# A change to a kernel

A Trainium2 kernel in Tile. Each change is traced through the code before it is run; then its result is given, and at the end why.

## The inputs

From the reference program:

~~~python
D_MODEL = 1024
BATCH = 1
SEQ = 1024
DEPTH = 1
ROPE_THETA = 10000.0
RMS_EPS = 1e-6
NEG_INF = -1e30
MLA_HEADS = 8
MLA_Q_RANK = 256
MLA_KV_RANK = 128
MLA_NOPE_DIM = 64
MLA_ROPE_DIM = 32
MLA_V_DIM = 64
MLA_QK_DIM = MLA_NOPE_DIM + MLA_ROPE_DIM
MLA_WIDTH = MLA_HEADS * MLA_V_DIM
Q_BLOCK = 128
DIL_CONFIGS = ((128, 1), (512, 4), (2048, 16))
DIL_GROUPS = len(DIL_CONFIGS)
DIL_HEADS_PER_GROUP = 8
DIL_HEAD_DIM = 64
DIL_HEADS = DIL_GROUPS * DIL_HEADS_PER_GROUP
DIL_QKV_WIDTH = DIL_HEADS * DIL_HEAD_DIM
DIL_WIDTH = DIL_HEADS_PER_GROUP * DIL_HEAD_DIM
IN_SPLITS = (MLA_Q_RANK, MLA_KV_RANK, MLA_ROPE_DIM, MLA_WIDTH,
             DIL_QKV_WIDTH, DIL_QKV_WIDTH, DIL_QKV_WIDTH, DIL_WIDTH,
             D_MODEL, D_MODEL)
IN_WIDTH = sum(IN_SPLITS)
kernel_name = "hybrid_mla_dilated_gated_encoder"
_drawn_inputs = setup_inputs
def setup_inputs(seed: int = 0) -> dict:
    key = jax.random.key(seed)
    ks = jax.random.split(key, 14)
    f32 = jnp.float32
    def normal(k, shape, fan_in):
        return jax.random.normal(k, shape, f32) * fan_in ** -0.5
    def gain(k, shape):
        return 1.0 + 0.02 * jax.random.normal(k, shape, f32)
    x = jax.random.normal(ks[0], (BATCH, SEQ, D_MODEL), f32)
    positions = jnp.broadcast_to(jnp.arange(SEQ, dtype=jnp.int32)[None, :], (BATCH, SEQ))
    return {
        "x": x,
        "positions": positions,
        "attn_norm_g": gain(ks[1], (DEPTH, D_MODEL)),
        "w_in": normal(ks[2], (DEPTH, D_MODEL, IN_WIDTH), D_MODEL),
        "b_gate": 0.02 * jax.random.normal(ks[3], (DEPTH, 2 * D_MODEL), f32),
        "mla_q_norm_g": gain(ks[4], (DEPTH, MLA_Q_RANK)),
        "mla_kv_norm_g": gain(ks[5], (DEPTH, MLA_KV_RANK)),
        "w_uq": normal(ks[6], (DEPTH, MLA_Q_RANK, MLA_HEADS * MLA_QK_DIM), MLA_Q_RANK),
        "w_ukv": normal(ks[7], (DEPTH, MLA_KV_RANK, MLA_HEADS * (MLA_NOPE_DIM + MLA_V_DIM)), MLA_KV_RANK),
        "w_o_mla": normal(ks[8], (DEPTH, MLA_WIDTH, D_MODEL), MLA_WIDTH),
        "w_o_dil": normal(ks[9], (DEPTH, DIL_WIDTH, D_MODEL), DIL_WIDTH),
        "w_out": normal(ks[10], (DEPTH, D_MODEL, D_MODEL), D_MODEL),
        "final_norm_g": gain(ks[11], (D_MODEL,)),
    }
def setup_inputs(seed=0):
    import zlib
    import numpy as np
    out = dict(_drawn_inputs(seed))
    spreads = {}
    factors = {'attn_norm_g': 8.0,
     'b_gate': 21.74,
     'mla_q_norm_g': 8.0,
     'mla_kv_norm_g': 8.0,
     'final_norm_g': 8.012}
    for name, (base, spread) in spreads.items():
        noise = np.random.default_rng([zlib.crc32(name.encode()), seed]).standard_normal(out[name].shape)
        drawn = base * np.exp(spread * noise) if base else spread * noise
        out[name] = __import__('jax').numpy.asarray(drawn.astype(out[name].dtype))
    for name, factor in factors.items():
        out[name] = (out[name] * factor).astype(out[name].dtype)
    return out
~~~

## The kernel

This version passes the check below. Parts that the changes do not touch are left out, as marked.

~~~python
from contextlib import ExitStack
import numpy as np
import concourse.bacc as bacc
import concourse.bass as bass
import concourse.tile as tile
from concourse import mybir
from concourse.bass_utils import run_bass_kernel_spmd
F32 = mybir.dt.float32
F32R = mybir.dt.float32r
I32 = mybir.dt.int32
AF = mybir.ActivationFunctionType
ALU = mybir.AluOpType
AX = mybir.AxisListType
PSUM = bass.MemoryType.PSUM
DRAM = bass.MemoryType.DRAM
S = 1024
D = 1024
EPS = 1e-6
NEG = -8e30
MAGIC = 12582912.0
INV_2PI = 0.15915493667125702
C_2PI = (6.28125, 0.0019350051879882812, 3.019915981956753e-07, 2.5579538487363607e-12)
# ... lines 23 to 35 stand in the diff
            next(gen)
        except StopIteration as e:
            return e.value
class Net:
# ... lines 40 to 48 left out
    def dma(self, out, in_):
        out, in_ = (x.bitcast(F32) if x.dtype == F32R else x for x in (out, in_))
        self.nc.sync.dma_start(out=out, in_=in_)
    def mm3(self, out, lh, ll, rh, rl, start, stop, skip=False):
        mm = self.nc.tensor.matmul
        mm(out, lh, rh, start=start, stop=False, skip_group_check=skip)
        mm(out, lh, rl, start=False, stop=False, skip_group_check=skip)
        return mm(out, ll, rh, start=False, stop=stop, skip_group_check=skip)
    def split(self, raw, h, l, sub):
        self.nc.scalar.copy(out=h, in_=raw)
        sub.tensor_tensor(out=l, in0=raw, in1=h.bitcast(F32), op=ALU.subtract)
    def wtile(self, src, wp=None, n=8, bufs=4):
        raw = self.wp.tile([128, 8, 128], F32, name="w_raw")
        wp = wp or self.wp
# ... lines 63 to 71 left out
    def at(self, w, i):
        return tuple(x[:, i % 4] for x in w[i // 4])
    def proj_steps(self, w, half, pool):
        ps = pool.tile([128, 512], F32, name="pj")
        t = slice(half * 512, half * 512 + 512)
        for kc in range(8):
# ... lines 78 to 88 left out
        self.ident, self.ga, self.gq, self.hb, self.iv = c[:, 0:128], c[:, 128:136], c[:, 136:139], c[:, 139:155], c[:64, 155:156]
# ... lines 90 to 96 left out
        for _ in range(3):
# ... lines 98 to 117 left out
    def latent_proj(self, lp, wl, xp, pj):
# ... lines 119 to 125 left out
        for half in range(2):
            ps = [pj.tile([128, 512], F32, name="pj") for _ in range(4)]
            todo = []
            for kc in range(8):
                self.load_x(half, kc, xp)
                if half == 0:
                    raw = wl.tile([128, 416], F32, name="wl_raw", bufs=3)
# ... lines 133 to 159 left out
        pt = pp.tile([128, 512], F32, name="pj")
# ... lines 161 to 191 left out
    def rope(self, pa, pb, cos, sin, tp):
        nc = self.nc
        v = nc.vector
        m = [tp.tile([128, 512], F32, name=f"rope_m{i}") for i in range(4)]
        for mi, (p, tab) in zip(m, ((pa, cos), (pb, sin), (pb, cos), (pa, sin))):
            v.tensor_tensor(out=mi, in0=p, in1=tab, op=ALU.mult)
        nc.gpsimd.tensor_tensor(out=m[0], in0=m[0], in1=m[1], op=ALU.subtract)
        nc.gpsimd.tensor_tensor(out=m[2], in0=m[2], in1=m[3], op=ALU.add)
        return m[0], m[2]
    def up_weights(self, lp):
# ... lines 202 to 206 left out
        for i in range(3):
            raw = lp.tile([128, 1024], F32, name="u_raw")
# ... lines 209 to 212 left out
    def latents(self, up, lp, tp, pj):
# ... lines 214 to 216 left out
        for half in range(2):
            c512 = slice(half * 512, half * 512 + 512)
# ... lines 219 to 234 left out
                pt = pj.tile([128, 512], F32, name="pj")
# ... lines 236 to 241 left out
            cos, sin = self.cos_m[:, c512], self.sin_m[:, c512]
# ... lines 243 to 255 left out
                ps = pj.tile([128, 512], F32, name="pj")
# ... lines 257 to 264 left out
            pa, pb = up_q(slice(512, 640)), up_q(slice(640, 768))
# ... lines 266 to 271 left out
                ps = pj.tile([128, 512], F32, name="pj")
# ... lines 273 to 277 left out
            for t in range(4):
                ps = pj.tile([128, 512], F32, name="pj")
# ... lines 280 to 284 left out
                r0 = half * 512 + t * 128
                self.dma(self.mv[r0:r0 + 128], st.rearrange("p h a d -> p (h a d)"))
    def dil_v(self, g, quad, tp, pj):
        nc, a = self.nc, self.a
        w = []
        for kk in range(2):
            raw = self.wp.tile([128, 4, 256], F32, name="w_raw")
            self.dma(raw, a["wv"][g * 2 + quad, kk])
            for k in range(0, 4, 2):
                wp = (self.wp, self.wpx)[kk]
# ... lines 295 to 298 left out
        for t in range(8):
            ps = pj.tile([128, 512], F32, name="pj")[:, :256]
            for kc in range(8):
                wh, wl = w[kc // 2]
                sl = slice(128 * t, 128 * t + 128)
# ... lines 304 to 306 left out
            if g < 2:
# ... lines 308 to 311 left out
                if g == 0:
                    dst = self.dv[0][128 * t + 64:128 * t + 192, x]
                else:
                    dst = self.dv[1].rearrange("(r m) x -> m r x", r=4)[32 * t:32 * t + 32, :, x]
                self.dma(dst, st.rearrange("p h a d -> p (h a d)"))
            else:
                st = tp.tile([128, 4, 64], F32, name="dv_s2")
                nc.scalar.mul(st, pv, f)
                self.dma(self.dv[2][128 * t:128 * t + 128, quad * 256:quad * 256 + 256], st.rearrange("p h d -> p (h d)"))
    def block_sums(self, sp, tp):
        nc, a = self.nc, self.a
        p = nc.gpsimd
        self.sh = [sp.tile([128, 4, 512], F32R, name=f"s{i}_h") for i in range(4)]
        self.sl = [sp.tile([128, 4, 512], F32R, name=f"s{i}_l") for i in range(4)]
        for kc in range(4):
            y = {}
            for i in range(2):
                for k in range(2):
                    x = y[i, k] = tp.tile([128, 512], F32, name=f"y{i}{k}", bufs=2)
                    c = kc + 4 * k
                    self.dma(x, a["xt"][i, :, c])
                    nc.scalar.mul(x, x, self.ga[:, c:c + 1])
            p.tensor_tensor(out=y[1, 1], in0=y[1, 0], in1=y[1, 1], op=ALU.add)
            p.tensor_tensor(out=y[1, 0], in0=y[0, 0], in1=y[1, 0], op=ALU.subtract)
            p.tensor_tensor(out=y[0, 0], in0=y[1, 1], in1=y[0, 0], op=ALU.subtract)
# ... lines 337 to 449 stand in the diff
        self.dma(z, self.zs[zj][:, c])
        self.nc.vector.tensor_tensor(out=x, in0=x, in1=z, op=ALU.mult)
        self.split(x, br[0][:, j, c], br[1][:, j, c], self.nc.gpsimd)
# ... lines 453 to 466 stand in the diff
                    yield
            while todo:
                while not self.dil_done:
                    yield
# ... lines 471 to 477 stand in the diff
        bp = right("brm", self.brm_pool)
        self.brm = [bp.tile([128, 4, S], F32R, name=f"brm_{c}") for c in "hl"]
        x_tile = lambda: self.ot.tile([128, 512], F32, name="br_x")
        t_tile = lambda: self.ot.tile([128, 512], F32, name="gate")
        todo = [(j, half) for j in range(3) for half in range(2)]
        for dt in range(8):
            if dt % 2 == 0:
                w = self.wtile(a["wod"][dt // 2])
            for half in range(2):
                c = slice(512 * half, 512 * half + 512)
                t, ps = yield from self.o_proj(1, dt, half, w, dt % 2 * 4, range(4), self.brd, t_tile(), pj)
                m1[dt, half] = self.m1_pool.tile([128, 512], F32, name=f"m1_{dt}{half}")
                nc.vector.scalar_tensor_tensor(out=m1[dt, half], in0=t, scalar=1.0, in1=ps, op0=ALU.add, op1=ALU.mult)
                if todo and todo[0][0] < self.mla_done:
                    j, h2 = todo.pop(0)
                    self.piece(self.ma, j, h2, j, self.brm, x_tile(), t_tile())
                yield
        while todo:
            while todo[0][0] >= self.mla_done:
# ... lines 497 to 511 left out
    def o_proj(self, i, dt, half, w, w0, js, br, t, pp, w3=None):
        c = slice(512 * half, 512 * half + 512)
        ps = pp.tile([128, 512], F32, name="pj")
        self.dma(t, self.gt[8 * i + dt][:, c])
        for j in js:
            wh, wl = self.at(w3, dt) if j == 3 and w3 else self.at(w, w0 + j)
# ... lines 518 to 521 left out
    def mla_attention(self, ap, pp):
        nc = self.nc
        v = nc.vector
        for pair in range(4):
# ... lines 526 to 528 left out
            for hh in range(2):
# ... lines 530 to 539 left out
                for u in range(4):
# ... lines 541 to 558 left out
                    for cp in range(4):
                        pt = pp.tile([128, 512], F32, name="pt", bufs=NB_PT)
                        for c2 in range(2):
                            for b2 in range(2):
                                kc = cp * 2 + c2
# ... lines 564 to 567 left out
                        pl = ap.tile([128, 512], F32R, name="pt_l", bufs=2)
                        self.split(pt, ph, pl, v)
                        for c2 in range(2):
                            kc = cp * 2 + c2
# ... lines 572 to 588 left out
        tp = pp.tile([128, 512], F32, name="pt", bufs=NB_PT)
        nc.tensor.transpose(tp[:8, :128], d.rearrange("p h b -> p (h b)"), self.ident)
        ds = ap.tile([128, 512], F32, name="av_t", bufs=2)[:8, :128]
        nc.scalar.copy(out=ds, in_=tp[:8, :128])
        self.dma(self.mr[pair, half].rearrange("h (b t) -> (h b) t", t=128), ds)
        r = ap.tile([128, 512], F32, name="bc", bufs=NB_BC)
        for hh in range(2):
# ... lines 596 to 610 left out
    def av_sum(self, av, out, ap, view=None):
        nc = self.nc
        t = ap.tile([128, 512], F32, name="av_t", bufs=2)[:64]
        nc.scalar.copy(out=t, in_=av[64:128])
# ... lines 615 to 617 left out
        nc.vector.tensor_tensor(out=out, in0=i0, in1=i1, op=ALU.add)
    def soft_block(self, s, mask, p, st, g, hh, b):
        nc = self.nc
        nm, den = st[:, g, 0, hh, b:b + 1], st[:, g, 1, hh, b:b + 1]
        nc.vector.tensor_tensor_reduce(out=p, in0=s, in1=mask, op0=ALU.add, op1=ALU.min, scale=-0.125, scalar=3e38, accum_out=nm)
        nc.scalar.activation(out=p, in_=p, func=AF.Exp, scale=-1.0, bias=nm, accum_out=den)
    def dil_head(self, g, h, hh, st, num, ap, pp):
        nc = self.nc
        mm = nc.tensor.matmul
        out = slice(64 * hh, 64 * hh + 64)
        pad = 128 if g == 0 else 0
        nch = 9 if g == 0 else 8
# ... lines 630 to 638 stand in the diff
            p = ap.tile([128, 512], F32, name="p", bufs=3)
            for i in range(2):
                b = u * 2 + i
                o = slice(256 * i, 256 * i + 256)
                qs = slice(128 * b, 128 * b + 128)
                ks = slice(128 * b, 128 * b + 256) if g == 0 else slice(256 * u, 256 * u + 256)
# ... lines 645 to 647 left out
                self.soft_block(s[:, o], mask, p[:, o], st, g, hh, b)
            self.feed(FEED[2 * g])
            pt = pp.tile([128, 512], F32, name="pt", bufs=NB_PT)
            order = ((0, 0), (1, 0), (0, 1), (1, 1)) if g == 0 else ((0, 0), (0, 1), (1, 0), (1, 1))
            for n, (c, i) in enumerate(order):
                self.anchor = nc.tensor.transpose(pt[:, 128 * n:128 * n + 128], p[:, 256 * i + 128 * c:256 * i + 128 * c + 128], self.ident)
            self.feed(FEED[2 * g + 1])
            if u % 2 == 0:
                av = pp.tile([128, 512], F32, name="av", bufs=NB_AV)
# ... lines 657 to 665 left out
            else:
# ... lines 667 to 670 left out
                for c in range(2):
                    for n, x in enumerate((th, tl)):
# ... lines 673 to 679 left out
    def dil_classes(self, pair, st, num, ap, pp):
# ... lines 681 to 685 left out
        qz = []
        for hh in range(2):
            h = 2 * pair + hh
            q = self.op.tile([128, 8, 2, 64], F32, name="op_b", bufs=2)
# ... lines 690 to 697 stand in the diff
            self.dma(vz[r, :, hh], self.dv[2].rearrange("(j u) x -> j u x", u=16)[:, :, c])
        nm, den = (st[:, 2, i].rearrange("p h b -> p b h") for i in range(2))
        P = []
        for u in range(2):
            s = self.sp.tile([128, 512], F32, name="s_ps", bufs=NB_S)
            s4 = s.rearrange("p (b h m) -> p b h m", b=4, h=2)
            for i in range(4):
                for hh in range(2):
                    self.anchor = mm(s4[:, i, hh], qz[hh][:, 4 * u + i].rearrange("p e m -> p (e m)"), k[:, hh, 4 * u + i], start=True, stop=True)
            b4 = slice(4 * u, 4 * u + 4)
# ... lines 708 to 710 left out
            v.tensor_tensor(out=p4, in0=s4, in1=nm[:, b4].unsqueeze(3).to_broadcast([128, 4, 2, 64]), op=ALU.add)
            nc.scalar.activation(out=p, in_=p, func=AF.Exp, scale=0.125)
            v.tensor_reduce(out=den[:, b4], in_=p4, axis=AX.X, op=ALU.add)
            self.feed(FEED[4])
            P.append(p)
        for u, p in enumerate(P):
# ... lines 717 to 746 left out
    def combine(self, pair, st, nums, ap, dx, pp):
        nc = self.nc
        v = nc.vector
        tp = pp.tile([128, 512], F32, name="pt", bufs=NB_PT)
        nc.tensor.transpose(tp[:96, :128], st.rearrange("p g a h b -> p (g a h b)"), self.ident)
        ts = ap.tile([128, 512], F32, name="av_t", bufs=2)[:96, :128]
        nc.scalar.copy(out=ts, in_=tp[:96, :128])
        self.dma(self.sd[pair].rearrange("g a h (b t) -> (g a h b) t", t=128), ts)
        sn = dx.tile([16, 3, 4, 64], F32, name="c_sn", bufs=1)
        for g in range(3):
            n = DIL[g]
            src = self.sd[pair, g].rearrange("a h t -> (a h t)")
# ... lines 759 to 779 left out
        v.tensor_tensor(out=dd[:, 0], in0=dd[:, 0], in1=dd[:, 1], op=ALU.add)
        v.tensor_tensor(out=dd[:, 0], in0=dd[:, 0], in1=dd[:, 2], op=ALU.add)
# ... lines 782 to 786 left out
        for half in range(2):
            c = slice(512 * half, 512 * half + 512)
# ... lines 789 to 792 left out
                v.tensor_tensor(out=nums[g][:, c], in0=nums[g][:, c], in1=r, op=ALU.mult)
            for g in (1, 2):
                nc.gpsimd.tensor_tensor(out=nums[0][:, c], in0=nums[0][:, c], in1=nums[g][:, c], op=ALU.add)
        self.dma(self.da[pair], nums[0])
# ... lines 797 to 803 stand in the diff
            mh = {}
            ml = mp.tile([128, 8, S], F32R, name="mg_l")
            early = lambda half, dt: (half, dt) in self.early
            pairs = sorted({dt // 2 for half in range(2) for dt in range(8) if not early(half, dt)})
            order = [(half, 2 * p + i) for p in pairs[:-2] for half in range(2) for i in range(2) if not early(half, 2 * p + i)]
            for half in range(2):
                left = [dt for dt in range(8) if (half, dt) not in order]
                a1, a2 = ([dt for dt in left if early(half, dt) == e] for e in (False, True))
                order += [(half, x) for _, x in sorted([((i + .5) / len(y), x) for y in (a1, a2) for i, x in enumerate(y)])]
            done = [[dt for h, dt in order if h == half] for half in range(2)]
            w = {}
            loads = [(kc, slice(512 * ch, 512 * ch + 512)) for ch in range(2) for kc in range(8)]
            for half, dt in order:
                c = slice(512 * half, 512 * half + 512)
                t = mp.tile([128, 512], F32, name="gate", bufs=5)
                if not early(half, dt):
                    if dt // 2 not in w:
                        w[dt // 2] = self.wtile(a["wom"][dt // 2], n=6)
                    t, ps = run_all(self.o_proj(0, dt, half, w[dt // 2], dt % 2 * 3, range(4), self.brm, t, pp, w3))
                else:
                    t, ps = run_all(self.o_proj(0, dt, half, None, 0, [3], self.brm, t, pp, w3))
                v.scalar_tensor_tensor(out=t, in0=t, scalar=1.0, in1=ps, op0=ALU.add, op1=ALU.mult)
                nc.gpsimd.tensor_tensor(out=t, in0=t, in1=self.m1[dt, half], op=ALU.add)
                mh[dt, half] = self.m1_pool.tile([128, 512], F32R, name=f"m1_{dt}{half}")
                self.split(t, mh[dt, half], ml[:, dt, c], v)
                kc, cs = loads.pop(0)
                raw = mp.tile([128, 512], F32, name="wo_raw", bufs=3)
# ... lines 831 to 837 stand in the diff
                for t in range(8):
                    ts = slice(128 * t, 128 * t + 128)
                    x = tp.tile([128, D], F32, name="x_res")
# ... lines 841 to 844 left out
                    for i, (lo, hi) in enumerate(zip(cuts, cuts[1:])):
                        cs = slice(lo, hi)
                        ps = pp.tile([128, 512], F32, name="pj")[:, :hi - lo]
                        for n, kc in enumerate(done[t // 4]):
                            self.mm3(ps, mh[kc, t // 4][:, 128 * (t % 4):128 * (t % 4) + 128], ml[:, kc, ts], oh[:, kc, cs], ol[:, kc, cs], n == 0, n == 7)
                        v.scalar_tensor_tensor(out=x[:, cs], in0=ps, scalar=0.5, in1=x[:, cs], op0=ALU.mult, op1=ALU.add)
                        nc.scalar.activation(out=y[:, cs], in_=x[:, cs], func=AF.Square, accum_out=ss[:, i:i + 1])
                        nc.gpsimd.tensor_tensor(out=x[:, cs], in0=x[:, cs], in1=gf[:, cs], op=ALU.mult)
                        if i == 0:
                            v.tensor_scalar(out=ss[:, 0:1], in0=ss[:, 0:1], scalar1=0.5 / D, scalar2=0.5 * EPS, op0=ALU.mult, op1=ALU.add)
                        else:
                            v.scalar_tensor_tensor(out=ss[:, i:i + 1], in0=ss[:, i:i + 1], scalar=0.5 / D, in1=ss[:, i - 1:i], op0=ALU.mult, op1=ALU.add)
# ... lines 857 to 861 left out
    def run(self):
        tc, nc = self.tc, self.nc
        with ExitStack() as ctx:
            dp = ctx.enter_context(tc.tile_pool(name="dram", bufs=1, space=DRAM))
            dt = lambda name, shape, d=F32: dp.tile(list(shape), d, name=name)
# ... lines 867 to 908 stand in the diff
                        self.dil_v(g, quad, vp, pj)
                    for x in (self.cos_d, self.sin_d):
                        for half in range(2):
                            c = slice(512 * half, 512 * half + 512)
                            nc.gpsimd.tensor_tensor(out=x[:, c], in0=x[:, c], in1=self.R[:, c], op=ALU.mult)
                    z = vp.tile([128, 8, 64], F32, name="zero", bufs=1)
# ... lines 915 to 939 stand in the diff
                    self.mask1 = m[:, 768:1280].rearrange("p (a b) -> p a b", b=256)
                    self.pt0 = [dx.tile([128, 19 * 128], F32R, name=f"pt0_{c}") for c in "hl"]
# ... lines 942 to 948 stand in the diff
                    self.stop = True
# ... lines 950 to 956 stand in the diff
    f = np.ascontiguousarray
    w = np.asarray(inputs["w_in"])[0].reshape(8, 128, 8096)
    ar = np.arange
    def cols(c):
        return f(w[:, :, c].transpose(1, 0, 2))
    tiles = [416 + 128 * i + ar(128) for i in range(4)]
    tiles += [5536 + 128 * i + ar(128) for i in range(4)]
    tiles += [6048 + 128 * i + ar(128) for i in range(16)]
    for g in range(3):
        for quad in range(2):
            for base in (928, 2464):
                for c in range(2):
                    tiles.append(np.concatenate([base + (g * 8 + quad * 4 + j) * 64 + c * 32 + ar(32) for j in range(4)]))
    wv = np.stack([cols(4000 + i * 256 + ar(256)).reshape(128, 2, 4, 256).transpose(1, 0, 2, 3) for i in range(6)])
    uq = np.asarray(inputs["w_uq"])[0].reshape(2, 128, 8, 96).transpose(1, 0, 2, 3)
    uq = np.concatenate([uq[..., s].reshape(128, 2, -1) for s in (slice(0, 64), slice(64, 80), slice(80, 96))], axis=2)
    ukv = np.asarray(inputs["w_ukv"])[0].reshape(128, 8, 2, 64).transpose(0, 2, 1, 3).reshape(128, 1024)
    wo = [np.asarray(inputs[n])[0].reshape(4, 128, 4, 2, 128).transpose(2, 1, 3, 0, 4) for n in ("w_o_mla", "w_o_dil")]
# ... lines 975 to 992 left out
        "wt": np.stack([cols(t) for t in tiles]),
# ... lines 994 to 1016 left out
~~~

## The check

Each version is built for the chip and then run in the instruction-level simulator with its race detector on. The run must end, and the outputs must be finite and agree with the reference within bounds. A version can fail by a data race, a semaphore race, a deadlock, NaN or inf, wrong values, a read of memory that it has not written, or a refusal by the build. The simulator fills memory that was never written with NaN and refuses most reads of bytes that still belong to an earlier tile. Tile gives a tile its slot at its first write; tiles of one tag take their slots in the order in which the code first writes them, while other ready work may be reordered; a deadlock over slots is found when the kernel is built. The race detector takes semaphore waits and drains, with what follows from them, as order. Queue order serves between TensorE's matmuls and transposes, except in the row-tile case below; on another engine it does not order a compute instruction's write after an earlier compute instruction's read, whatever the distance. It also counts as data races, when nothing orders them, two engines on one PSUM bank and 32-partition quadrant, reads included; two matmuls from different row tiles of one tiling mode into one bank and quadrant; and two Pool instructions in which different Q7 cores both read or both write the same 16 partitions, the cores being counted from each operand's start partition. A wait on an engine's compute instruction covers its earlier compute instructions. Most reads of SBUF or PSUM bytes last written under another tensor's name are refused, padding included.

## Change 1, to the kernel above

~~~diff
--- before.py
+++ after.py
@@ -23,13 +23,13 @@
 PI_LO = 3.1415925
 QK_SCALE = float(np.float32(96.0 ** -0.5))
 FIRST_FEED = 19
-FEED = (1.9, 1.35, 1.2, 1.25, 2, 3, 0.7, 0.7)
+FEED = (1.9, 1.35, 1.2, 1.25, 2, 3, 1.1, 1.1)
 NB_BC = 4
 NB_A = 6
 NB_S, NB_PT, NB_PJ, NB_AV = 4, 2, 1, 1
 DIL = (1, 4, 16)
 T_ZM, T_QK = 0, 24
-ZG_PAIRS = ((8, 2), (10, 5), (12, 8), (14, 11))
+LEAD = 5
 def run_all(gen):
     while True:
         try:
@@ -337,113 +337,156 @@
             p.tensor_tensor(out=y[0, 1], in0=y[0, 1], in1=y[0, 0], op=ALU.subtract)
             for i, x in enumerate((y[1, 1], y[0, 0], y[1, 0], y[0, 1])):
                 self.split(x, self.sh[i][:, kc], self.sl[i][:, kc], nc.vector)
-    def block_pair(self, first, tp, pp):
-        nc, a = self.nc, self.a
-        p, v = nc.gpsimd, nc.vector
-        self.pairs += 1
-        raw = []
+    def block_loads(self, n, item):
+        raw = [self.raw_pools[n % 2].tile([128, 8, 128], F32, name="w_raw") for _ in range(2)]
         for i in range(2):
-            raw.append(self.wp.tile([128, 8, 128], F32, name="w_raw") if self.pairs % 3 == 0 else tp.tile([128, 8, 128], F32, name="w_raw", bufs=4))
-            self.dma(raw[i], a["wt"][first + i])
-        b = {(k, i): raw[i][:, 4 * k:4 * k + 4] for k in range(2) for i in range(2)}
-        hx = lambda i, k: tuple(x[:, 4 * k:4 * k + 4, 512 * i:512 * i + 512] for x in (self.hTh, self.hTl))
-        sx = lambda i: (self.sh[i], self.sl[i])
-        ps = {n: pp.tile([128, 512], F32, name=f"st_{n}") for n in "abcd"}
-        def operand(x):
-            wp = (self.wp, self.wpx)[self.turn % 2]
-            self.turn += 1
+            self.dma(raw[i], self.a["wt"][item[0] + i])
+        self.blk[n] = {(k, i): raw[i][:, 4 * k:4 * k + 4] for k in range(2) for i in range(2)}
+    def block_minus(self, j, items):
+        n, k = divmod(j, 7)
+        if n < len(items) and k in (2, 3, 4, 6):
+            b = self.blk[n]
+            out, x, y = {2: ((0, 0), (0, 1), (0, 0)), 3: ((0, 1), (1, 1), (0, 1)), 4: ((0, 0), (1, 1), (0, 0)), 6: ((1, 0), (1, 0), (0, 0))}[k]
+            self.nc.gpsimd.tensor_tensor(out=b[out], in0=b[x], in1=b[y], op=ALU.subtract)
+    def block_operand(self, j, items):
+        n, k = divmod(j, 7)
+        if n < len(items):
+            wp = (self.wp, self.wpx)[j % 2]
             h = wp.tile([128, 4, 128], F32R, name="w_h", bufs=4)
             l = wp.tile([128, 4, 128], F32R, name="w_l", bufs=4)
-            self.split(x, h, l, p)
-            return h, l
-        def product(bank, w, act, start, stop=False):
-            for kc in range(4):
-                self.mm3(ps[bank], w[0][:, kc], w[1][:, kc], act[0][:, kc], act[1][:, kc], start and kc == 0, stop and kc == 3, skip=True)
-        def minus(out, x, y):
-            p.tensor_tensor(out=b[out], in0=x, in1=b[y], op=ALU.subtract)
-        def copied(bank):
-            x = tp.tile([128, 512], F32, name="st_c", bufs=2)
-            nc.scalar.copy(out=x, in_=ps[bank])
-            return x
-        b11, b21, t1, t3, t2, b22, t4 = (0, 0), (1, 0), (0, 0), (0, 1), (0, 0), (1, 1), (1, 0)
-        w1, w2 = operand(b[b11]), operand(b[b21])
-        minus(t1, b[0, 1], b11)
-        minus(t3, b[b22], (0, 1))
-        product("a", w1, hx(0, 0), True)
-        product("b", w2, hx(0, 1), True, True)
-        w1, w2 = operand(b[t1]), operand(b[t3])
-        minus(t2, b[b22], t1)
-        product("c", w1, sx(0), True)
-        u = copied("a")
-        v.tensor_tensor(out=ps["b"], in0=ps["b"], in1=u, op=ALU.add)
-        product("d", w2, sx(2), True)
-        w1, w2 = operand(b[b22]), operand(b[t2])
-        minus(t4, b[b21], t2)
-        u = copied("c")
-        t = tp.tile([128, 512], F32, name="st_t")
-        v.tensor_tensor(out=t, in0=ps["d"], in1=u, op=ALU.add)
-        product("a", w2, sx(1), False, True)
-        product("c", w1, sx(3), False, True)
-        product("d", operand(b[t4]), hx(1, 1), False, True)
-        u = copied("a")
-        for bank, x in (("a", t), ("c", u), ("d", u)):
-            v.tensor_tensor(out=ps[bank], in0=ps[bank], in1=x, op=ALU.add)
-        return {(0, 0): ps["b"], (1, 0): ps["c"], (0, 1): ps["d"], (1, 1): ps["a"]}
-    def zg_pair(self, first, tp, pp):
-        nc = self.nc
-        out = self.block_pair(T_ZM + first, tp, pp)
-        st = [tp.tile([128, S], F32, name=f"dq_st{c}0") for c in range(2)]
-        for half in range(2):
+            self.split(self.blk[n][((0, 0), (1, 0), (0, 0), (0, 1), (0, 0), (1, 1), (1, 0))[k]], h, l, self.nc.gpsimd)
+            self.opd[j] = h, l
+    def block_product(self, j, ps):
+        k = j % 7
+        hx = lambda i, c: tuple(x[:, 4 * c:4 * c + 4, 512 * i:512 * i + 512] for x in (self.hTh, self.hTl))
+        act = (lambda: hx(0, 0), lambda: hx(0, 1), lambda: self.s[0], lambda: self.s[2], lambda: self.s[1], lambda: self.s[3], lambda: hx(1, 1))[k]()
+        w = self.opd.pop(j)
+        out = ps["abcdacd"[k]]
+        for kc in range(4):
+            self.mm3(out, w[0][:, kc], w[1][:, kc], act[0][:, kc], act[1][:, kc], k < 4 and kc == 0, k in (1, 4, 5, 6) and kc == 3, skip=True)
+    def block_steps(self, n, item, ps, tp):
+        nc = self.nc
+        v, act = nc.vector, nc.scalar
+        a, b, c, d = (ps[x] for x in "abcd")
+        tmp = {}
+        def copied(i, x):
+            tmp[i] = tp.tile([128, 512], F32, name="st_c", bufs=2)
+            act.copy(out=tmp[i], in_=x)
+        def both():
+            tmp["t"] = tp.tile([128, 512], F32, name="st_t")
+            v.tensor_tensor(out=tmp["t"], in0=d, in1=tmp[1], op=ALU.add)
+        add = lambda x, i: v.tensor_tensor(out=x, in0=x, in1=tmp[i], op=ALU.add)
+        steps = {
+            2: [lambda: copied(0, a)],
+            3: [lambda: add(b, 0)],
+            4: [lambda: copied(1, c)],
+            5: [both],
+            6: [lambda: copied(2, a), lambda: add(a, "t")],
+            7: [lambda: add(c, 2)],
+            9: [lambda: add(d, 2)],
+        }
+        _, g, quad, which = item
+        parts = 2 if g < 2 else 1
+        dst = (self.dq if which == 0 else self.dk)[g][quad]
+        off = 64 if (g == 0 and which) else 0
+        st = {}
+        def tiles(half):
             for i in range(2):
-                z = tp.tile([128, 512], F32, name=f"rope_m{i}")
-                self.zg_out(first + i, half, out[i, half], z, st[i][:, 512 * half:512 * half + 512])
-    def zg_out(self, i, half, ps, z, t):
-        nc = self.nc
-        c = slice(512 * half, 512 * half + 512)
-        nc.vector.tensor_tensor(out=z, in0=ps, in1=self.R[:, c], op=ALU.mult)
-        if i < 8:
-            nc.scalar.activation(out=t, in_=z, func=AF.Tanh, scale=0.5)
-            nc.gpsimd.tensor_tensor(out=t, in0=t, in1=z, op=ALU.mult)
-            nc.gpsimd.tensor_tensor(out=t, in0=t, in1=z, op=ALU.add)
-            self.dma(self.zs[i][:, c], t)
-        else:
-            nc.scalar.activation(out=t, in_=z, func=AF.Tanh, scale=0.5, bias=self.hb[:, i - 8:i - 7])
-            self.dma(self.gt[i - 8][:, c], t)
-    def dil_qk(self, g, quad, which, tp, pp):
-        nc, a = self.nc, self.a
-        v = nc.vector
-        parts = 2 if g < 2 else 1
-        st = [[tp.tile([128, S], F32R if g < 2 else F32, name=f"dq_st{c}{p}") for p in range(parts)] for c in range(2)]
-        out = self.block_pair(T_QK + (g * 2 + quad) * 4 + which * 2, tp, pp)
-        for half in range(2):
+                if g < 2:
+                    st[i, half] = tp.tile([128, 2, 512], F32R, name=f"dq_st{i}{half}")
+                else:
+                    st[i, half] = st[i, 0] if half else tp.tile([128, S], F32, name=f"dq_st{i}0")
+        def rope(half, pa, pb):
             c512 = slice(half * 512, half * 512 + 512)
-            pa, pb = o = out[0, half], out[1, half]
             cos, sin = self.cos_d[:, c512], self.sin_d[:, c512]
-            m = [tp.tile([128, 512], F32, name=f"rope_m{i}") for i in range(2)]
-            for x, y in zip(m, (pb, pa)):
-                v.tensor_tensor(out=x, in0=y, in1=sin, op=ALU.mult)
-            for x in o:
-                v.tensor_tensor(out=x, in0=x, in1=cos, op=ALU.mult)
-            for x, y, op in zip(o, m, (ALU.subtract, ALU.add)):
-                v.tensor_tensor(out=x, in0=x, in1=y, op=op)
-            for c in range(2):
+            m = []
+            def sines():
+                for i, x in enumerate((pb, pa)):
+                    m.append(tp.tile([128, 512], F32, name=f"rope_m{i}"))
+                    v.tensor_tensor(out=m[i], in0=x, in1=sin, op=ALU.mult)
+            def cosines():
+                for x in (pa, pb):
+                    v.tensor_tensor(out=x, in0=x, in1=cos, op=ALU.mult)
+            def sums():
+                v.tensor_tensor(out=pa, in0=pa, in1=m[0], op=ALU.subtract)
+                v.tensor_tensor(out=pb, in0=pb, in1=m[1], op=ALU.add)
+            return sines, cosines, sums
+        def views(half, i, x):
+            if g == 0:
+                return x, [st[i, half][:, p] for p in range(2)]
+            if g == 1:
+                return x.rearrange("p (m r) -> p r m", r=4), [st[i, half][:, p].rearrange("p (r m) -> p r m", r=4) for p in range(2)]
+            return x.rearrange("p (m b e) -> p e b m", b=8, e=2), [st[i, half].rearrange("p (e b m) -> p e b m", e=2, b=8)[:, :, :, 32 * half:32 * half + 32]]
+        def high(half, o):
+            tiles(half)
+            for i in range(2):
+                x, y = views(half, i, o[i])
+                for e in ((slice(None),) if g < 2 else (0, 1)):
+                    ix = (slice(None), e) if g == 2 else slice(None)
+                    act.copy(out=y[0][ix], in_=x[ix])
+        def low(half, o):
+            if g < 2:
+                for i in range(2):
+                    x, y = views(half, i, o[i])
+                    v.tensor_tensor(out=y[1], in0=x, in1=y[0].bitcast(F32), op=ALU.subtract)
+        def store(half):
+            if g == 2:
+                if half:
+                    for i in range(2):
+                        self.dma(dst[i, :, 0], st[i, 0])
+                return
+            for i in range(2):
                 if g == 0:
-                    src, dst = o[c], [x[:, c512] for x in st[c]]
-                elif g == 1:
-                    src = o[c].rearrange("p (m r) -> p r m", r=4)
-                    dst = [x.rearrange("p (r m) -> p r m", r=4)[:, :, 128 * half:128 * half + 128] for x in st[c]]
+                    self.dma(dst[i, :, :, off + 512 * half:off + 512 * half + 512], st[i, half])
                 else:
-                    src = o[c].rearrange("p (m b e) -> p e b m", b=8, e=2)
-                    dst = st[c][0].rearrange("p (e b m) -> p e b m", e=2, b=8)[:, :, :, 32 * half:32 * half + 32]
-                    for e in range(2):
-                        nc.scalar.copy(out=dst[:, e], in_=src[:, e])
-                    continue
-                self.split(src, dst[0], dst[1], v)
-        off = 64 if (g == 0 and which) else 0
-        dst = (self.dq if which == 0 else self.dk)[g]
-        for c in range(2):
-            for p in range(parts):
-                self.dma(dst[quad * 4:quad * 4 + 4, p, c, :, off:off + S], st[c][p])
+                    for p in range(2):
+                        self.dma(dst[i, :, p].rearrange("x (r m) -> x r m", r=4)[:, :, 128 * half:128 * half + 128], st[i, half][:, p].rearrange("p (r m) -> p r m", r=4))
+        put = lambda k, f: steps.setdefault(k, []).append(f)
+        r0, r1 = rope(0, b, c), rope(1, d, a)
+        put(7, r0[0])
+        put(8, r0[1])
+        put(8, r0[2])
+        put(9, r1[0])
+        put(10, lambda: high(0, (b, c)))
+        put(10, r1[1])
+        put(11, r1[2])
+        put(11, lambda: low(0, (b, c)))
+        put(12, lambda: high(1, (d, a)))
+        put(12, lambda: store(0))
+        put(12, lambda: low(1, (d, a)))
+        put(13, lambda: store(1))
+        return steps
+    def blocks(self, items, tp, pp):
+        self.blk, self.opd = {}, {}
+        self.raw_pools = (self.wp, tp)
+        self.s = [(h, l) for h, l in zip(self.sh, self.sl)]
+        places = 7 * len(items)
+        steps, ps = {}, {}
+        for n in range(2):
+            self.block_loads(n, items[n])
+        for j in range(LEAD):
+            self.block_minus(j, items)
+            self.block_operand(j, items)
+        self.block_minus(LEAD, items)
+        with self.tc.manual_schedule():
+            for x in range(1, places + 14):
+                n, k = divmod(x - 1, 7)
+                j = x - 1
+                if j < places:
+                    if k == 0:
+                        ps[n] = {c: pp.tile([128, 512], F32, name=f"st_{c}{n % 2}") for c in "abcd"}
+                        steps[n] = self.block_steps(n, items[n], ps[n], tp)
+                    self.block_product(j, ps[n])
+                todo = []
+                for m, y in ((n, k + 1), (n - 1, k + 8)):
+                    if m in steps:
+                        todo += steps[m].pop(y, [])
+                for f in todo:
+                    f()
+                self.block_operand(j + LEAD, items)
+                self.block_minus(j + LEAD + 1, items)
+                if k == 2 and n + 2 < len(items):
+                    self.block_loads(n + 2, items[n + 2])
     def piece(self, src, j, half, zj, br, x, z):
         c = slice(half * 512, half * 512 + 512)
         self.dma(x, src[j][:, c])
@@ -453,14 +496,24 @@
     def fillers(self, pj):
         nc, tc, a = self.nc, self.tc, self.a
         todo = [(j, half) for j in range(4) for half in range(2)]
-        with tc.tile_pool(name="zt", bufs=2, side="right") as tp:
+        with tc.tile_pool(name="zt", reuse_waits="tile", bufs=2, side="right") as tp:
             z_tile = lambda: tp.tile([128, 512], F32, name="zg_z")
             t_tile = lambda: tp.tile([128, 512], F32, name="zg_t")
-            for i in [4, 5, 6, 7, 0, 1, 2, 3, *range(16, 24)]:
+            for i in [4, 5, 6, 7, 0, 1, 2, 3, *range(16, 24), *range(8, 16)]:
                 w = self.wtile(a["wt"][T_ZM + i])
                 for half in range(2):
+                    c = slice(half * 512, half * 512 + 512)
                     ps = yield from self.proj_steps(w, half, pj)
-                    self.zg_out(i, half, ps, z_tile(), t_tile())
+                    z, t = z_tile(), t_tile()
+                    nc.vector.tensor_tensor(out=z, in0=ps, in1=self.R[:, c], op=ALU.mult)
+                    if i < 8:
+                        nc.scalar.activation(out=t, in_=z, func=AF.Tanh, scale=0.5)
+                        nc.gpsimd.tensor_tensor(out=t, in0=t, in1=z, op=ALU.mult)
+                        nc.gpsimd.tensor_tensor(out=t, in0=t, in1=z, op=ALU.add)
+                        self.dma(self.zs[i][:, c], t)
+                    else:
+                        nc.scalar.activation(out=t, in_=z, func=AF.Tanh, scale=0.5, bias=self.hb[:, i - 8:i - 7])
+                        self.dma(self.gt[i - 8][:, c], t)
                     if self.dil_done and todo:
                         j, h2 = todo.pop(0)
                         self.piece(self.da, j, h2, 4 + j, self.brd, z_tile(), t_tile())
@@ -471,7 +524,7 @@
                 j, h2 = todo.pop(0)
                 self.piece(self.da, j, h2, 4 + j, self.brd, z_tile(), t_tile())
         self.ht_pool.close()
-        right = lambda name, stack, bufs=1: stack.enter_context(tc.tile_pool(name=name, bufs=bufs, side="right"))
+        right = lambda name, stack, bufs=1: stack.enter_context(tc.tile_pool(name=name, reuse_waits="tile", bufs=bufs, side="right"))
         self.m1_pool = right("m1", self.end_pools)
         m1 = self.m1 = {}
         self.ot = right("ot", self.end_pools, 2)
@@ -630,9 +683,11 @@
         q = self.op.tile([128, 2, S], F32R, name="op_b", bufs=2)
         k = self.op.tile([128, S + 128], F32R, name="op_a", bufs=2)
         vv = self.op.tile([128, 9, 128], F32R, name="op_c", bufs=2)
+        hr = slice(32 * (h % 4), 32 * (h % 4) + 32)
         for rows in (slice(0, 64), slice(64, 128)):
-            self.dma(q[rows], self.dq[g][h].rearrange("p c r t -> (c r) p t"))
-        self.dma(k[:, :S + pad], self.dk[g][h].rearrange("a c r t -> (a c r) t"))
+            self.dma(q[rows], self.dq[g][h // 4][:, hr])
+        for p in range(2):
+            self.dma(k[64 * p:64 * p + 64, :S + pad], self.dk[g][h // 4][:, hr, p])
         self.dma(vv[:, :nch], self.dv[g].rearrange("(c p) x -> p c x", p=128)[:, :, 128 * h:128 * h + 128])
         for u in range(4):
             s = self.sp.tile([128, 512], F32, name="s_ps", bufs=NB_S)
@@ -690,8 +745,11 @@
             for e in range(2):
                 r, c = slice(64 * e, 64 * e + 64), slice(512 * e, 512 * e + 512)
                 nc.gpsimd.memset(q[r, :, 1 - e], 0.0)
-                self.dma(q[r, :, e], self.dq[2][h, 0].rearrange("c r t -> (c r) t")[:, c].rearrange("r (b m) -> r b m", b=8))
-                self.dma(k[r, hh], self.dk[2][h, 0].rearrange("c r t -> (c r) t")[:, c].rearrange("r (b m) -> r b m", b=8))
+                hr = slice(32 * (h % 4), 32 * (h % 4) + 32)
+                for i in range(2):
+                    ri = slice(64 * e + 32 * i, 64 * e + 32 * i + 32)
+                    self.dma(q[ri, :, e], self.dq[2][h // 4, i, hr, 0, c].rearrange("r (b m) -> r b m", b=8))
+                    self.dma(k[ri, hh], self.dk[2][h // 4, i, hr, 0, c].rearrange("r (b m) -> r b m", b=8))
             qz.append(q)
             r, c = slice(64 * hh, 64 * hh + 64), slice(128 * pair + 64 * hh, 128 * pair + 64 * hh + 64)
             nc.gpsimd.memset(vz[r, :, 1 - hh], 0.0)
@@ -797,7 +855,7 @@
     def output(self, pp):
         nc, a, tc = self.nc, self.a, self.tc
         v = nc.vector
-        with tc.tile_pool(name="w3", bufs=1) as w3p, tc.tile_pool(name="wo", bufs=1) as wp, tc.tile_pool(name="mg", bufs=1) as mp:
+        with tc.tile_pool(name="w3", reuse_waits="tile", bufs=1) as w3p, tc.tile_pool(name="wo", reuse_waits="tile", bufs=1) as wp, tc.tile_pool(name="mg", reuse_waits="tile", bufs=1) as mp:
             w3 = self.wtile(a["wom3"], wp=w3p, bufs=2)
             oh = wp.tile([128, 8, D], F32R, name="wout_h")
             ol = wp.tile([128, 8, D], F32R, name="wout_l")
@@ -831,7 +889,7 @@
                 self.dma(raw, a["w_out"][128 * kc:128 * kc + 128, cs])
                 self.split(raw, oh[:, kc, cs], ol[:, kc, cs], v)
             self.brm_pool.close()
-            with tc.tile_pool(name="fin", bufs=2) as tp:
+            with tc.tile_pool(name="fin", reuse_waits="tile", bufs=2) as tp:
                 gf = tp.tile([128, D], F32, name="g_fin", bufs=1)
                 self.dma(gf, a["g_final"].partition_broadcast(128))
                 nc.gpsimd.tensor_scalar(out=gf, in0=gf, scalar1=-1.0, scalar2=None, op0=ALU.mult)
@@ -867,42 +925,41 @@
             self.qn, self.kn = dt("s_qn", (512, 2, S), F32R), dt("s_kn", (512, 2, S), F32R)
             self.qr, self.kp = dt("s_qr", (2, 128, 2, S), F32R), dt("s_kp", (32, 2, S), F32R)
             self.mv = dt("s_mv", (S, 1024), F32R)
-            self.dq = [dt(f"s_dq{g}", (8, 2 if g < 2 else 1, 2, 32, S), F32R if g < 2 else F32) for g in range(3)]
-            self.dk = [dt(f"s_dk{g}", (8, 2 if g < 2 else 1, 2, 32, S + (128 if g == 0 else 0)), F32R if g < 2 else F32) for g in range(3)]
+            self.dq = [dt(f"s_dq{g}", (2, 2, 128, 2 if g < 2 else 1, S), F32R if g < 2 else F32) for g in range(3)]
+            self.dk = [dt(f"s_dk{g}", (2, 2, 128, 2 if g < 2 else 1, S + (128 if g == 0 else 0)), F32R if g < 2 else F32) for g in range(3)]
             self.dv = [dt("s_dv0", (S + 128, 1024), F32R), dt("s_dv1", (S, 1024), F32R), dt("s_dv2", (S, 512))]
             self.zs, self.gt = dt("s_zs", (8, 128, S)), dt("s_gt", (16, 128, S))
             self.ma, self.da = dt("s_ma", (4, 128, S)), dt("s_da", (4, 128, S))
             self.mr, self.sd, self.rr = dt("s_mr", (4, 2, 2, 512)), dt("s_sd", (4, 3, 2, 2, S)), dt("s_rr", (4, 6, S))
-            cp = ctx.enter_context(tc.tile_pool(name="const", bufs=1))
+            cp = ctx.enter_context(tc.tile_pool(name="const", reuse_waits="tile", bufs=1))
             self.constants(cp)
             self.rs, self.cst = dt("s_rs", (8, 128)), dt("s_cs", (64, 2, S))
             self.rcol = cp.tile([128, 8], F32, name="rcol")
             self.ht_pool = ExitStack()
             self.end_pools = ExitStack()
             self.brm_pool = ExitStack()
-            self.wp = ctx.enter_context(tc.tile_pool(name="wp", bufs=2, side="right"))
-            hp = self.ht_pool.enter_context(tc.tile_pool(name="ht", bufs=1, side="right"))
+            self.wp = ctx.enter_context(tc.tile_pool(name="wp", reuse_waits="tile", bufs=2, side="right"))
+            hp = self.ht_pool.enter_context(tc.tile_pool(name="ht", reuse_waits="tile", bufs=1, side="right"))
             self.R = hp.tile([128, S], F32, name="R")
             self.hTh = hp.tile([128, 8, S], F32R, name="hT_h")
             self.hTl = hp.tile([128, 8, S], F32R, name="hT_l")
-            self.turn = self.pairs = 0
-            with tc.tile_pool(name="wpx", bufs=2, side="right") as self.wpx, tc.tile_pool(name="cosd", bufs=1, side="right") as dpool, ExitStack() as sums:
-                with tc.tile_pool(name="pj_a", bufs=NB_A, space=PSUM) as pj, tc.tile_pool(name="dvp", bufs=3, side="right") as vp:
-                    with tc.tile_pool(name="lp", bufs=1) as lp, tc.tile_pool(name="pj_l", bufs=8 - NB_A, space=PSUM) as pl:
-                        with tc.tile_pool(name="wl", bufs=1) as wl, tc.tile_pool(name="xp", bufs=3) as xp:
+            with tc.tile_pool(name="wpx", reuse_waits="tile", bufs=2, side="right") as self.wpx, tc.tile_pool(name="cosd", reuse_waits="tile", bufs=1, side="right") as dpool, ExitStack() as sums:
+                with tc.tile_pool(name="pj_a", reuse_waits="tile", bufs=NB_A, space=PSUM) as pj, tc.tile_pool(name="dvp", reuse_waits="tile", bufs=3, side="right") as vp:
+                    with tc.tile_pool(name="lp", reuse_waits="tile", bufs=1) as lp, tc.tile_pool(name="pj_l", reuse_waits="tile", bufs=8 - NB_A, space=PSUM) as pl:
+                        with tc.tile_pool(name="wl", reuse_waits="tile", bufs=1) as wl, tc.tile_pool(name="xp", reuse_waits="tile", bufs=3) as xp:
                             self.latent_proj(lp, wl, xp, pj)
                             self.tables(xp)
                             self.token_factors(xp, pl)
-                        with tc.tile_pool(name="cosm", bufs=1) as mpool, tc.tile_pool(name="up", bufs=1) as lp:
+                        with tc.tile_pool(name="cosm", reuse_waits="tile", bufs=1) as mpool, tc.tile_pool(name="up", reuse_waits="tile", bufs=1) as lp:
                             self.cos_m, self.sin_m = self.table(mpool, "cs_m", 32)
                             self.cos_d, self.sin_d = self.table(dpool, "cs_d", 0)
                             up = self.up_weights(lp)
-                            with tc.tile_pool(name="lt", bufs=2) as tp:
+                            with tc.tile_pool(name="lt", reuse_waits="tile", bufs=2) as tp:
                                 self.latents(up, lp, tp, pl)
                             self.dil_v(0, 0, vp, pj)
                             self.dil_v(0, 1, vp, pj)
-                    sp = sums.enter_context(tc.tile_pool(name="sums", bufs=1))
-                    with tc.tile_pool(name="bs", bufs=1) as tp:
+                    sp = sums.enter_context(tc.tile_pool(name="sums", reuse_waits="tile", bufs=1))
+                    with tc.tile_pool(name="bs", reuse_waits="tile", bufs=1) as tp:
                         self.block_sums(sp, tp)
                         self.dil_v(1, 0, vp, pj)
                     for g, quad in ((1, 1), (2, 0), (2, 1)):
@@ -915,25 +972,19 @@
                     nc.gpsimd.memset(z, 0.0)
                     for r in (0, S + 64):
                         self.dma(self.dv[0][r:r + 64].rearrange("r (a b) -> (r a) b", b=512), z.rearrange("p a b -> p (a b)"))
-                        self.dma(self.dk[0][:, :, :, :, r:r + 64].rearrange("h a c r t -> (a c r) h t"), z)
-                with tc.tile_pool(name="dt", bufs=1, side="right") as tp, tc.tile_pool(name="st", bufs=2, space=PSUM) as pp:
-                    zg, n = list(ZG_PAIRS), 0
-                    for quad in range(2):
-                        for g in range(3):
-                            for which in range(2):
-                                self.dil_qk(g, quad, which, tp, pp)
-                                n += 1
-                                if zg and zg[0][1] == n:
-                                    self.zg_pair(zg.pop(0)[0], tp, pp)
+                        for p in range(2):
+                            self.dma(self.dk[0][:, :, :, p, r:r + 64].rearrange("q c x t -> x (q c) t"), z[:, 0:4])
+                with tc.tile_pool(name="dt", reuse_waits="tile", bufs=1, side="right") as tp, tc.tile_pool(name="st", reuse_waits="tile", bufs=1, space=PSUM) as pp:
+                    self.blocks([(T_QK + (g * 2 + quad) * 4 + which * 2, g, quad, which) for quad in range(2) for g in range(3) for which in range(2)], tp, pp)
             at = ExitStack()
-            pp = ctx.enter_context(tc.tile_pool(name="at", bufs=1, space=PSUM))
-            pj = at.enter_context(tc.tile_pool(name="pj_b", bufs=NB_PJ, space=PSUM))
+            pp = ctx.enter_context(tc.tile_pool(name="at", reuse_waits="tile", bufs=1, space=PSUM))
+            pj = at.enter_context(tc.tile_pool(name="pj_b", reuse_waits="tile", bufs=NB_PJ, space=PSUM))
             self.dil_done, self.mla_done, self.brm, self.early, self.stop = False, 0, None, [], False
             self.fill = self.fillers(pj)
             for _ in range(FIRST_FEED):
                 next(self.fill)
-            with tc.tile_pool(name="op", bufs=1) as self.op, tc.tile_pool(name="ap", bufs=1) as ap:
-                with tc.tile_pool(name="dx", bufs=1) as dx, tc.tile_pool(name="at_s", bufs=1, space=PSUM) as self.sp:
+            with tc.tile_pool(name="op", reuse_waits="tile", bufs=1) as self.op, tc.tile_pool(name="ap", reuse_waits="tile", bufs=1) as ap:
+                with tc.tile_pool(name="dx", reuse_waits="tile", bufs=1) as dx, tc.tile_pool(name="at_s", reuse_waits="tile", bufs=1, space=PSUM) as self.sp:
                     m = dx.tile([128, 1280], F32, name="masks")
                     self.dma(m, self.a["masks"])
                     self.mask0 = m[:, 0:768].rearrange("p (a b) -> p a b", b=256)
@@ -942,7 +993,7 @@
                     for x in self.pt0:
                         nc.gpsimd.memset(x.bitcast(F32).rearrange("p (s q) -> p s q", q=128)[:, 0:19:9], 0.0)
                     self.dil_attention(ap, dx, pp)
-                with tc.tile_pool(name="brd", bufs=1) as bp, tc.tile_pool(name="at_s2", bufs=2, space=PSUM) as self.sp2:
+                with tc.tile_pool(name="brd", reuse_waits="tile", bufs=1) as bp, tc.tile_pool(name="at_s2", reuse_waits="tile", bufs=2, space=PSUM) as self.sp2:
                     self.brd = [bp.tile([128, 4, S], F32R, name=f"brd_{c}") for c in "hl"]
                     self.dil_done = True
                     self.mla_attention(ap, pp)
@@ -950,7 +1001,7 @@
                     for _ in self.fill:
                         pass
             at.close()
-            with tc.tile_pool(name="yo", bufs=5, space=PSUM) as py:
+            with tc.tile_pool(name="yo", reuse_waits="tile", bufs=5, space=PSUM) as py:
                 self.output(py)
             self.end_pools.close()
 def _layout(inputs):
~~~

### Trace

1. Hunks in order.
 - Constants: `FEED` and a new `LEAD = 5`. `ZG_PAIRS` is removed.
 - `block_pair`, `zg_pair`, `zg_out` and `dil_qk` are replaced by `block_loads`, `block_minus`, `block_operand`, `block_product`, `block_steps` and `blocks`. They touch tags `w_raw`, `w_h`, `w_l`, `st_c`, `st_t`, `rope_m*`, `dq_st*` and PSUM tags `st_a0`..`st_d1`.
 - `fillers`: tiles 8..15 move here and `zg_out` is inlined.
 - `dil_head` and `dil_classes`: reads of `dq` and `dk` follow a new layout.
 - Pools gain `reuse_waits="tile"`.
 - - `run`: `dq`/`dk` become (2, 2, 128, parts, S), with S + 128 in `dk[0]`, the zero fill of `dk[0]` is rewritten, and the `st` pool has `bufs=1`.

2. The weight algebra. Operands 0..6 take blocks (0,0), (1,0), (0,0), (0,1), (0,0), (1,1), (1,0), which are b11, b21, t1, t3, t2, b22, t4. `block_minus` at k=2 writes (0,0) = (0,1) − (0,0), which is t1. At k=3 it writes (0,1) = (1,1) − (0,1), which is t3. At k=4 it writes (0,0) = (1,1) − (0,0), which is t2. At k=6 it writes (1,0) = (1,0) − (0,0), which is t4. Each equals the removed `minus` call. Is b11 overwritten before operand 0 splits it? The prologue runs minus(j) then operand(j), so operands 0 and 1 come before minus(2). Order is right.

3. Products. The banks `"abcdacd"` take activations hx(0,0), hx(0,1), s0, s2, s1, s3, hx(1,1). The old code gave a: b11·hx(0,0) then t2·s1; b: b21·hx(0,1); c: t1·s0 then b22·s3; d: t3·s2 then t4·hx(1,1). The pairs agree. Start falls on k<4 only, each in its own bank. One matmul output fits one 2 KiB bank, as the Trainium skill's PSUM page states, and eight tags with one buffer fill exactly eight banks.

4. PSUM reuse. Item n's steps run at y=2..13, and item n+2 first writes the same bank at y=15. Every read of the earlier tile is therefore issued before its successor's first write. No slot cycle comes from these tags.

5. Sums by place. y=2 copies a after product 0 (y=1). y=3 adds it to b (written at y=2). y=4 copies c (y=3). y=5 forms t = d + copy (d written at y=4). y=6 copies a after product 4 (y=5) and then adds t. y=7 adds the copy to c (product 5 at y=6), and y=9 adds it to d (product 6 at y=7). This matches the old sums. `st_c` has two buffers: the third copy lives y=6..9, and the next item's first copy at y=9 takes the slot of the second copy, last read at y=5. Closed.

6. `w_h`/`w_l`: at place j the operands j..j+5 are live, six in all, three in each of `wp` and `wpx`, against `bufs=4`. Room is enough.

7. Raw weights. `block_loads` says `raw = [self.raw_pools[n % 2].tile([128, 8, 128], F32, name="w_raw") for _ in range(2)]`, with `self.raw_pools = (self.wp, tp)`. How many slots does tag `w_raw` have in each pool? For n=0 the pool is `wp`, opened with `bufs=2`: two tiles, two slots. For n=1 it is `tp`, opened as `tc.tile_pool(name="dt", reuse_waits="tile", bufs=1, side="right")`. The call passes no `bufs`, so the tag has one slot there. The removed code carried `name="w_raw", bufs=4` on its `tp` tile; that argument is gone.

8. Trip n=1 by hand. `blocks` calls `block_loads(1, ...)` in `for n in range(2)`. `self.dma(raw[0], ...)` takes the only slot. `self.dma(raw[1], ...)` needs the same slot, so it must follow every access to `raw[0]`. Those accesses come later: operand 7 and operand 8 split blocks (0,0) and (1,0) of `raw[0]`, and `block_minus` at j=9 computes (0,0) = (0,1) − (0,0).

9. Could `raw[0]` be finished without `raw[1]`? Block (0,1) is `raw[1][:, 0:4]`, because the dictionary is `(k, i): raw[i][:, 4 * k:4 * k + 4]`. Minus at j=9 therefore reads `raw[1]` and writes `raw[0]`; minus at j=11 also needs block (1,1) in `raw[1]`. So `raw[0]` cannot be released until `raw[1]` has been filled, while `raw[1]` cannot be filled until `raw[0]` is released. Reordering of ready work cannot break that, since the dependence is on data. The two tiles share a tag through `name="w_raw"`: elsewhere in the kernel tiles meant to coexist in a one-buffer pool get distinct names (`s{i}_h`, `brm_{c}`). The finding is a slot cycle.

10. Other slots in `dt`. `st_t` lives y=5..6, and the next item writes it seven places later. `rope_m0/1` are read at y=8 and rewritten at y=9, then read at y=11 and rewritten at the next item's y=7, all in code order. `dq_st{i}{half}` is stored at y=12 or 13 and rewritten seven places later. None needs two coexisting tiles.

11. Layout. `dst[i, :, :, off + 512 * half:...]` is (128, 2, 512), matching `st[i, half]`. The read `dq[g][h // 4][:, hr]` is (2, 32, 2, 1024) into a (64, 2, 1024) slice. Does the differing rank matter? The old store wrote a (4, 32, S) slice from a (128, S) tile and passed, so a differing rank is not refused in itself. The element order c, row, part, token agrees. The zero fill gives (128, 4, 64) on both sides and covers both pads of `dk[0]`.

12. `fillers`: the inlined code matches `zg_out`, and tiles 8..15 write `gt[0..7]`, which the zg pairs wrote before. Lines 63–71 of `wtile` are left out, and nothing here rests on them. The meanings of `manual_schedule` and `reuse_waits` are not printed; neither can supply a second slot.

13. Weighing. Algebra, banks, sums and layout hold. The `w_raw` tag in `dt` has one slot for two tiles that must be live together, at the first odd item and on every schedule. The forecast is that scheduling stalls at the second load of item 1, and the build reports a slot deadlock before anything runs.

Verdict before the run: it deadlocks (chance of passing: 4 in 100).

### Result

The version deadlocked.

~~~text
DeadlockException: Deadlock detected!
Tile w_raw_2632 (needed by I-2634, InstDMACopy from kernel.py::51) is waiting for a slot of tag 'w_raw' (without tag= or offset=, a tile's tag is its name) of pool 'dt' (bufs=1); all of that tag's slots are held by w_raw_2631.
If the tiles on a line above must be live at the same time, raise bufs= for their tag or give some of them another tag.
  line 1066, in kernel: r = run_bass_kernel_spmd(program(arrays), [arrays], core_ids=[0])
  line 1061, in program: with tile.TileContext(nc, schedule_with_timeline_sim=True) as tc:
~~~

## Trying a fix

Steps 7 to 9 found this fault: `w_raw_2631` and `w_raw_2632` are the two tiles of item 1, and pool `dt` gives tag `w_raw` one slot (bufs=1). A repair needs two slots at the shared allocation in `block_loads`; that matches the default of `wp`.

~~~diff
--- before.py
+++ after.py
@@ -339,5 +339,5 @@
                 self.split(x, self.sh[i][:, kc], self.sl[i][:, kc], nc.vector)
     def block_loads(self, n, item):
-        raw = [self.raw_pools[n % 2].tile([128, 8, 128], F32, name="w_raw") for _ in range(2)]
+        raw = [self.raw_pools[n % 2].tile([128, 8, 128], F32, name="w_raw", bufs=2) for _ in range(2)]
         for i in range(2):
             self.dma(raw[i], self.a["wt"][item[0] + i])
~~~

Item n + 2 is loaded at place 7n + 2. Operand 7n + 6, the last use of item n's raw tiles, was issued at place 7n + 1, so two slots close the cycle. Tags of `dt` then take 8 + 4 + 2 + 4 + 16 = 34 KiB per partition, against 42 KiB in the removed code. The remaining risk is a second fault in the new schedule or layout that the build never reached; the recount finds none. Chance of passing: 82 in 100.

The patched version passed the check.

The patched version passed, so two slots cure the fault for the check, and no second fault showed in the schedule or the layout; it was not run on a chip. The patch adds no order and gives up nothing of the change: loads still alternate between the pools. The same line serves both pools, and no other printed place needs mending.

## Why change 1 failed

The deciding rule comes from the message and the code: a tag has `bufs` slots in its pool, and tiles that must be live together need one each. Before the change the `tp` tiles carried `name="w_raw", bufs=4`, which overrode the pool's own `bufs=1`; the rewrite dropped that argument. The tiles made from `wp` were covered by that pool's default of two.

On a chip. The build stops while the instructions are being ordered, so no program exists and nothing reaches a chip.

The trace in hindsight. The forecast was right. Steps 7 to 9 decided it. Two side statements are false. Step 9 says that elsewhere tiles meant to coexist in a one-buffer pool get distinct names; `dil_classes` keeps two `q` tiles of one name, `op_b`, in pool `op` (`bufs=1`), and its call gives them two slots with `bufs=2`. Distinct names are one way to coexist, a `bufs=` argument another. Step 10: "stored at y=12 or 13 and rewritten seven places later". Seven places separate two first writes; `dq_st{i}0` is rewritten at y=17 and `dq_st{i}1` at y=19 at the earliest (an item with g=2 makes no `dq_st{i}1`), at least four places after the stores. Step 12 assumed that `reuse_waits` and `manual_schedule` add no slot; the message's bufs=1 bears that out. The pass of the patched version agrees with steps 2 to 6 and step 11 on algebra, bank reuse and layout, as far as the simulator shows.

To carry over. When a rewrite moves a tile allocation and drops a `bufs=` argument, compare the pool's own `bufs` with the number of tiles of that tag that one computation reads together, for each pool the call can choose.
